# A change to a kernel

A Trainium2 kernel in Tile. Each change is traced through the code before it is run; then its result is given, and at the end why.

## The inputs

From the reference program:

~~~python
D_MODEL = 1024
BATCH = 1
SEQ = 512
DEPTH = 2
DEC_BATCH = 1
DEC_SEQ = 512
PAST_LEN = 128
N_META = 16
MLA_HEADS = 16
MLA_Q_LORA = 768
MLA_KV_LORA = 256
MLA_D_NOPE = 64
MLA_D_ROPE = 32
MLA_D_V = 64
MLA_SCALE = (MLA_D_NOPE + MLA_D_ROPE) ** -0.5
ROPE_BASE = 10000.0
Q_BLOCK = 128
HG_HEADS = 8
HG_D_K = 128
HG_D_V = D_MODEL // HG_HEADS
HG_HK = HG_HEADS * HG_D_K
HG_HV = HG_HEADS * HG_D_V
HG_CHUNK = 64
D_FF = 2816
CONV_WIDTH = 3
ALPHA = (2 * DEPTH) ** 0.25
BETA = (8 * DEPTH) ** -0.25
EPS = 1e-6
N_MLA_LAYERS = (DEPTH + 1) // 2
N_HGRN_LAYERS = DEPTH // 2
kernel_name = "hybrid_mla_hgrn2_convffn_encoder"
_drawn_inputs = setup_inputs
def setup_inputs(seed: int = 0) -> dict:
    key = jax.random.key(seed)
    ks = jax.random.split(key, 24)
    f32 = jnp.float32
    def nrm(k, shape, fan_in, scale=1.0):
        return jax.random.normal(k, shape, f32) * (scale * fan_in ** -0.5)
    def gain(k, shape):
        return 1.0 + 0.02 * jax.random.normal(k, shape, f32)
    NA, NB = N_MLA_LAYERS, N_HGRN_LAYERS
    return {
        "x_prompt": jax.random.normal(ks[0], (BATCH, SEQ, D_MODEL), f32),
        "x_sample": jax.random.normal(ks[1], (DEC_BATCH, DEC_SEQ, D_MODEL), f32),
        "meta_tokens": jax.random.normal(ks[2], (N_META, D_MODEL), f32),
        "mla_w_in": nrm(ks[3], (NA, D_MODEL, MLA_Q_LORA + MLA_KV_LORA + MLA_D_ROPE), D_MODEL),
        "mla_q_norm": gain(ks[4], (NA, MLA_Q_LORA)),
        "mla_kv_norm": gain(ks[5], (NA, MLA_KV_LORA)),
        "mla_w_uq": nrm(ks[6], (NA, MLA_Q_LORA, MLA_HEADS * (MLA_D_NOPE + MLA_D_ROPE)), MLA_Q_LORA),
        "mla_w_ukv": nrm(ks[7], (NA, MLA_KV_LORA, MLA_HEADS * (MLA_D_NOPE + MLA_D_V)), MLA_KV_LORA),
        "mla_w_o": nrm(ks[8], (NA, MLA_HEADS * MLA_D_V, D_MODEL), MLA_HEADS * MLA_D_V, BETA),
        "hgrn_w_in": nrm(ks[9], (NB, D_MODEL, 3 * HG_HK + 2 * HG_HV), D_MODEL),
        "hgrn_lower_bound": 0.1 * jax.random.normal(ks[10], (2, DEPTH, HG_HK), f32),
        "hgrn_o_norm": gain(ks[11], (NB, HG_HV)),
        "hgrn_w_o": nrm(ks[12], (NB, HG_HV, D_MODEL), HG_HV, BETA),
        "ffn_w_up": nrm(ks[13], (DEPTH, D_MODEL, 2 * D_FF), D_MODEL),
        "ffn_conv_w": nrm(ks[14], (DEPTH, CONV_WIDTH, 2 * D_FF), CONV_WIDTH),
        "ffn_conv_b": 0.02 * jax.random.normal(ks[15], (DEPTH, 2 * D_FF), f32),
        "ffn_w_down": nrm(ks[16], (DEPTH, D_FF, D_MODEL), D_FF, BETA),
        "ln_gain": gain(ks[17], (DEPTH, 2, D_MODEL)),
        "ln_bias": 0.02 * jax.random.normal(ks[18], (DEPTH, 2, D_MODEL), f32),
    }
def setup_inputs(seed=0):
    import zlib
    import numpy as np
    out = dict(_drawn_inputs(seed))
    spreads = {}
    factors = {'meta_tokens': 4.173,
     'mla_q_norm': 8.0,
     'mla_kv_norm': 8.0,
     'hgrn_lower_bound': 3.116,
     'hgrn_o_norm': 8.0,
     'ffn_conv_b': 6.282}
    for name, (base, spread) in spreads.items():
        noise = np.random.default_rng([zlib.crc32(name.encode()), seed]).standard_normal(out[name].shape)
        drawn = base * np.exp(spread * noise) if base else spread * noise
        out[name] = __import__('jax').numpy.asarray(drawn.astype(out[name].dtype))
    for name, factor in factors.items():
        out[name] = (out[name] * factor).astype(out[name].dtype)
    return out
~~~

## The kernel

This version passes the check below. Parts that the changes do not touch are left out, as marked.

~~~python
import math
from collections import deque
from contextlib import ExitStack
import numpy as np
import concourse.bass as bass
import concourse.tile as tile
from concourse import mybir
from concourse._compat import with_exitstack
F32 = mybir.dt.float32
F32R = mybir.dt.float32r
I32 = mybir.dt.int32
AF = mybir.ActivationFunctionType
ALU = mybir.AluOpType
AX = mybir.AxisListType
PSUM = bass.MemoryType.PSUM
D = 1024
META = 16
T = 528
HT = T // 2
NK = D // 128
DFF = 2816
NJ = DFF // 128
HEADS = 16
HG = 8
QL = 768
KVL = 256
EPS = 1e-6
ALPHA = 4 ** 0.25
SCALE = 96 ** -0.5
NKT = 5
PLAIN = ((0, 0), (1, 0), (7, 0), (0, 1), (7, 1))
SUMS_AT = ((1, 0), (0, 1))
LNW = 4
SKIP = 0
XB = 2
LAZY = False
LATE = ((0, 0),)
ROPE_Q = (64, 32, 96, 0)
SPARE_Q = (96, 0, 64, 32)
NPL = 3
RMSP = 1000
RMSO = ((0, 1, 2, 3, 4, 5, 6, 7), (0, 4, 1, 5, 2, 6, 3, 7))
LAG = 3
N0 = 4
LOAD0 = 9
LOADS = (0, 1, 2, 3, 4, 5, 6, 8)
DEFY = 0
MIXW = 0
ORDER = "0v1fr"
ROW_STEPS = (8, 2)
FILL_STEPS = (0, 1, 2, 5, 7, 9)
MAX_STEPS = {3: (0,), 4: (1,), 5: (2,), 6: (3,), 7: (4, 5, 6), 8: (7, 8), 9: (9,)}
LN_EXP = "natural_log_exp_and_others"
MG = ((0, 1, 2), (3, 4, 5), (6, 7))
P_QN, P_KVN, P_ON, P_LB, P_LN, P_CONV = 0, 6, 8, 16, 48, 112
P_ALL = P_CONV + 2 * 44 * 4
def down_pieces(ms):
    per = 1024 // (128 * len(ms))
    return [range(k, min(k + per, NJ)) for k in range(0, NJ, per)]
def halves(ap):
    return ap.rearrange("p (c t) -> p c t", c=2)
class Weights:
    def __init__(self, tc, pool, plan):
        self.nc = tc.nc
        self.plan = plan
        self.pool = pool
        self.raw, self.ready = deque(), deque()
        self.nd = self.ns = self.pos = 0
        self.sums = self.staging = None
        self.kept = self.last = None
        self.places, self.loaded = {}, set()
        self.shared = kept_places(plan)
    def parts(self):
        self.last = self.pool.tile([128, 2, 1024], F32R, tag="w", name="w", bufs=3)
        return self.last[:, 0], self.last[:, 1]
    @staticmethod
    def columns(key, aps):
        if key[0] == "mix":
            return 512 if key[3] == 3 else 1024
        return math.prod(aps[0].shape) // 128
    def split(self, src, n, engine):
        h, l = self.parts()
        self.nc.scalar.copy(h[:, :n], src)
        engine.tensor_tensor(l[:, :n], src, h[:, :n].bitcast(F32), op=ALU.subtract)
        return h, l
    def split_parts(self, srcs, engine):
        h, l = self.parts()
        for i, src in enumerate(srcs):
            cs = slice(512 * i, 512 * i + 512)
            self.nc.scalar.copy(h[:, cs], src)
            engine.tensor_tensor(l[:, cs], src, h[:, cs].bitcast(F32), op=ALU.subtract)
        return h, l
    def _load(self):
        raws = []
        key, aps = self.plan[self.nd]
        place = piece_place(key)
        for ap in () if place in self.loaded else aps:
            r = self.pool.tile([128, 1024], F32, tag="wraw", name="wraw", bufs=3)
            if len(ap.shape) == 3:
                m, _, c = ap.shape
                dst, ap = r[:, : m * c].rearrange("p (m c) -> p m c", m=m), ap.rearrange("m p c -> p m c")
            else:
                dst = r[:, : ap.shape[-1]]
            self.nc.sync.dma_start(dst, ap)
            raws.append(r)
        self.raw.append(raws)
        if place in self.shared:
            self.loaded.add(place)
        self.nd += 1
    def _split(self):
        key, aps = self.plan[self.ns]
        raws = self.raw.popleft()
        place = piece_place(key)
        if place in self.places:
            parts = self.parts()
            n = self.columns(key, aps)
            self.nc.sync.dma_start(self.last[:, :, :n].bitcast(F32), self.kept[self.places[place]][:, :, :n])
            self.ready.append(parts)
            self.ns += 1
            return
        if key[0] == "mix":
            self.ready.append(self._mix(key, raws))
        else:
            n = math.prod(aps[0].shape) // 128
            on_dve = key[0] in ("rope", "v", "rows") or key[0] == "up" and (key[2] == 0 or key[3] in (0, 1, NJ + 2)) or key[0] == "down" and (self.ns % 2 or key[1:4] in ((1, 1, 2), (1, 1, 3)))
            self.ready.append(self.split(raws[0][:, :n], n, self.nc.vector if on_dve else self.nc.gpsimd))
        if place in self.shared:
            n = self.columns(key, aps)
            self.places[place] = len(self.places)
            self.nc.sync.dma_start(self.kept[self.places[place]][:, :, :n], self.last[:, :, :n].bitcast(F32))
        self.ns += 1
    def _mix(self, key, raws):
        nc = self.nc
        i, place = key[3], key[1] == "h"
        if i == 0:
            self.sums = raws
            return self.split(raws[0], 1024, nc.vector if place else nc.vector)
        if i == 1:
            v, g = self.sums
            a11, a12, a21, a22 = v[:, :512], v[:, 512:], g[:, :512], g[:, 512:]
            s1 = self.staging()[:, :512]
            s2, s3, s4 = (a11, a21, a12) if place else (self.staging()[:, :512] for _ in range(3))
            nc.gpsimd.tensor_tensor(s1, a21, a22, op=ALU.add)
            nc.gpsimd.tensor_tensor(s3, a11, a21, op=ALU.subtract)
            nc.gpsimd.tensor_tensor(s2, s1, a11, op=ALU.subtract)
            nc.gpsimd.tensor_tensor(s4, a12, s2, op=ALU.subtract)
            self.sums = (s2, s1), (s3, s4), (a22,)
        return self.split_parts(self.sums[i - 1], nc.gpsimd if i in ((2,) if place else (2,)) else nc.vector)
    def get(self, key):
        assert self.plan[self.pos][0] == key, (self.plan[self.pos][0], key)
        last = len(self.plan)
        while self.ns < min(self.pos + 2, last):
            while self.nd < min(self.ns + 2, last):
                self._load()
            self._split()
        while self.nd < min(self.ns + 2, last):
            self._load()
        self.pos += 1
        return self.ready.popleft()
def attention_fill(p):
    n = p + 1
    if n == HEADS:
        return []
    s, i = divmod(n, HEADS // 2)
    out = [("pair", s, i)]
    if p % 2 == 0:
        n += 1
        if n < HEADS:
            out.append(("rope", n // 8, n % 8 // 2))
    else:
        out.append(("v", s, i // 2))
    return out
FIRST_FILL = {4: ("rope", 0, 0), 5: ("pair", 0, 0), 8: ("v", 0, 0)}
IN_ORDER = (tuple(range(9)), (8,) + tuple(range(8)))
FIRST_ROWS = ((0,), (1,), (2, 3), (4, 5), (6, 7))
def hgrn_units():
    return [(h, s) for s in range(2) for h in range(HG)]
def hgrn_order():
    out = []
    for h, s in hgrn_units():
        out.append(("p", h, s))
        if h % 2 == ((h // 2, s) in LATE):
            out.append(("v", h // 2, s))
    return out
def mixed(h, s):
    return (h, s) not in PLAIN
def piece_place(key):
    kind = key[0]
    if kind == "mix":
        return ("mix", key[2][1], key[2][3], key[3]) if key[1] == "h" else None
    if kind == "p":
        return "p", key[1], key[3]
    if kind == "v":
        return ("v", key[1], key[3]) if len(key) == 4 else ("av", key[2])
    if kind == "in":
        return "in", key[2]
    if kind in ("rope", "pair"):
        return kind, *key[2:]
    if kind in ("wo", "up"):
        return kind, key[1], key[3]
    return None
def kept_places(plan):
    places = [piece_place(key) for key, _ in plan]
    return {p for p in places if p and places.count(p) > 1}
def weight_plan(a):
    plan = []
    def add(key, *aps):
        plan.append((key, aps))
    def fill(f):
        kind, s, i = f
        if kind == "rope":
            add(f, a["w_uqr"][i])
        elif kind == "pair":
            add(f + ("q",), a["w_uqn"][i])
            add(f + ("k",), a["w_uk"][i])
        else:
            add(f, a["w_uv"][i])
    def block(layer):
        def down(s, g, i):
            n = 128 * len(MG[i])
            for ks in down_pieces(MG[i]):
                add(("down", layer, s, g, ks[0]), a[f"w_dn{layer}_{i}"][:, ks[0] * n : (ks[-1] + 1) * n])
# ... lines 223 to 263 left out
    block(1)
    return plan
@with_exitstack
def tile_trunk(ctx: ExitStack, tc: tile.TileContext, a: dict, dbg=None):
# ... lines 268 to 270 left out
    def open_pool(name, bufs=1, **kw):
        cm = tc.tile_pool(name=name, bufs=bufs, reuse_waits="tile", **kw)
        return cm, cm.__enter__()
    def close(*cms):
        for cm in cms:
            cm.__exit__(None, None, None)
    dram = ctx.enter_context(tc.tile_pool(name="dram", bufs=1, space=bass.MemoryType.DRAM))
    o_dr = [dram.tile([NK, 128, T], F32, tag=f"o{i}", name=f"o_dr{i}") for i in range(4)]
    x_dr = [dram.tile([128, NK, T], F32, tag=f"x{i}", name=f"x_dr{i}") for i in range(6)]
    g_dr = [dram.tile([NJ, 128, 2, T], F32, tag=f"g{i}", name=f"g_dr{i}") for i in range(2)]
    acc_dr = dram.tile([NK + 1, 128, T], F32, tag="acc", name="acc_dr")
    const = ctx.enter_context(tc.tile_pool(name="const", bufs=1, side="left"))
    prm = const.tile([128, P_ALL], F32, name="prm")
    ones = const.tile([128, 128], F32, name="ones")
    nc.vector.memset(ones, 1.0)
    eps = const.tile([128, 1], F32, name="eps")
    nc.vector.memset(eps, EPS)
    W = Weights(tc, ctx.enter_context(tc.tile_pool(name="wts", bufs=1, side="left")), weight_plan(a))
    W.kept = dram.tile([len(W.shared), 128, 2, 1024], F32, tag="kept", name="kept_dr")
    def act_pool(s):
        cm, pool = open_pool(f"act{s}", side="right" if s else "left")
        h = pool.tile([128, NK, T], F32R, name=f"ah{s}")
        l = pool.tile([128, NK, T], F32R, name=f"al{s}")
        return cm, (h, l)
# ... lines 295 to 300 left out
    def lookup(out, src, func, **kw):
        name = {AF.Ln: LN_EXP, AF.Exp: LN_EXP, AF.Silu: "silu_and_others", AF.Sigmoid: "sigmoid_and_others"}[func]
        if name != Table.name:
            with ExitStack() as st:
                for u in Table.users[-24:]:
                    st.enter_context(tc.issue_after(u))
                Table.load = nc.scalar.preload_act_table_set(name).ins
            Table.name, Table.users = name, []
        with tc.issue_after(Table.load):
            Table.users.append(nc.scalar.activation(out, src, func, **kw).ins)
    side = deque()
    def tick():
        if side:
            gen, wait = side[0]
            if wait > 0:
                side[0][1] -= 1
                return
            try:
                side[0][1] = next(gen) or 0
            except StopIteration:
                side.popleft()
    def drain():
        while side:
            for _ in side[0][0]:
                pass
            side.popleft()
    def later(gen, wait=0):
        side.append([gen, wait])
    def split(h, l, src, eh, el):
        if eh is nc.scalar:
            nc.scalar.copy(h, src)
        else:
            eh.tensor_copy(h, src)
        el.tensor_tensor(l, src, h.bitcast(F32), op=ALU.subtract)
    def linear(ps, wh, wl, x, ks, w0=0, x0=0, c_range=(0, 1), first=True, last=True):
        xh, xl = x
        for c in c_range:
            cs = slice(c * HT, (c + 1) * HT)
            out = ps[c] if isinstance(ps, list) else ps[:, c, :HT]
            n = len(ks)
            for i, k in enumerate(ks):
                ws = slice(w0 + i * 128, w0 + (i + 1) * 128)
                mm(out, wh[:, ws], xh[:, x0 + k, cs], start=first and i == 0, stop=False)
                mm(out, wh[:, ws], xl[:, x0 + k, cs], start=False, stop=False)
                mm(out, wl[:, ws], xh[:, x0 + k, cs], start=False, stop=last and i == n - 1)
    def colsum(ps, src, t0=0):
        w = (T - t0) // 2
        for c in range(2):
            mm(ps[c][:, :w], ones, src[:, t0 + c * w : t0 + (c + 1) * w], start=True, stop=True)
    def rstd(ps, n, v, r, t, t0=0, less=None):
        w = (T - t0) // 2
        for c in range(2):
            nc.scalar.activation(
                v[:, t0 + c * w : t0 + (c + 1) * w], ps[c][:, :w], AF.Identity, bias=eps, scale=1.0 / n
            )
        v, r, t = v[:, t0:], r[:, t0:], t[:, t0:]
        if less is not None:
            nc.vector.tensor_tensor(v, v, less[:, t0:], op=ALU.subtract)
        lookup(r, v, AF.Ln)
        lookup(r, r, AF.Exp, scale=-0.5)
        newton(r, v, t)
    def newton(r, v, t):
        nc.scalar.activation(t, r, AF.Square, scale=math.sqrt(0.5))
        nc.vector.tensor_tensor(t, t, v, op=ALU.mult)
        nc.vector.scalar_tensor_tensor(r, t, 1.5, r, op0=ALU.subtract, op1=ALU.mult)
    class Psum:
        pool = cm = tiles = None
    def psum_phase(name, tiles):
        if Psum.cm:
            close(Psum.cm)
        Psum.cm, Psum.pool = open_pool(name, space=PSUM)
        Psum.tiles = tiles
    def mtile():
        return Psum.pool.tile([128, 2, 512], F32, tag="mm", name="mm", bufs=Psum.tiles)
    def bank(tag="mm1", bufs=3):
        return Psum.pool.tile([128, 512], F32, tag=tag, name=tag, bufs=bufs)
    def psum_pair():
        if not Psum.tiles:
            return [bank(), bank()]
        t = mtile()
        return [t[:, 0], t[:, 1]]
    def load_o(layer, s, ks, ring):
        for k in ks:
            r = ring("or")
            nc.sync.dma_start(r, o_dr[2 * layer + s][k])
            split(act[s][0][:, k], act[s][1][:, k], r, nc.scalar, nc.vector if k % 2 else nc.gpsimd)
    def mla():
        keep_cm, keep = open_pool("rope", side="left")
        cosT = keep.tile([128, T], F32, name="cosT")
        sinT = keep.tile([128, T], F32, name="sinT")
        ident = keep.tile([128, 128], F32, name="ident")
        kr = [keep.tile([128, T], F32, name=f"kr{s}") for s in range(2)]
        rqh, rql = (keep.tile([128, T], F32R, name=f"rq{n}") for n in "hl")
        qh, ql = ([keep.tile([128, T], F32R, name=f"{n}{j}") for j in range(4)] for n in ("qh", "ql"))
        kh, kl = ([keep.tile([128, T + 64], F32R, name=f"{n}{j}") for j in range(4)] for n in ("kh", "kl"))
        vh = [keep.tile([128, NKT - 1, 192], F32R, name=f"vh{j}") for j in range(3)]
        vl = [keep.tile([128, NKT - 1, 192], F32R, name=f"vl{j}") for j in range(3)]
        vz = [keep.tile([80, 192], F32R, name=f"vz{j}") for j in range(3)]
        def copies(t, rows, c0=16):
            return t[rows, T:].rearrange("p (a b) -> p a b", b=32)[:, :, c0 : c0 + 16]
        def split_keys(j, rows, src, eh, el):
            last = src[:, 1, HT - 16 :].unsqueeze(1).to_broadcast([rows.stop - rows.start, 2, 16])
            for h, l, x in ((halves(kh[j][rows, :T]), halves(kl[j][rows, :T]), src), (copies(kh[j], rows), copies(kl[j], rows), last)):
                (eh.copy if eh is nc.scalar else eh.tensor_copy)(h, x)
                el.tensor_tensor(l, x, h.bitcast(F32), op=ALU.subtract)
        def rope(dst, ps):
            rsw = rqh.bitcast(F32)
            nc.vector.tensor_copy(halves(dst), ps[:, :, :HT])
            nc.vector.stream_shuffle(rsw, dst, [(i + 16) % 32 for i in range(32)])
            nc.gpsimd.tensor_tensor(dst, dst, cosT, op=ALU.mult)
            nc.vector.tensor_tensor(rsw, rsw, sinT, op=ALU.mult)
            nc.vector.tensor_tensor(dst, dst, rsw, op=ALU.add)
        psum_phase("ips", 4)
        ip_cm, ip = open_pool("in", side="left")
        def load_x(s, ks):
            for k in ks:
                r = ip.tile([128, T], F32, tag="xr", name="xr", bufs=2)
                nc.scalar.dma_start(r, a["xT"][s, :, k])
                e = (nc.scalar, nc.vector) if k % 2 == 0 else (nc.vector, nc.vector if s == 0 else nc.gpsimd)
                split(act[s][0][:, k], act[s][1][:, k], r, *e)
        def rms(s, raws, ss):
            rr = []
            for i, n in enumerate((QL, KVL)):
                ps = psum_pair()
                colsum(ps, ss[i])
                r = ip.tile([128, T], F32, tag=f"r{i}", name="r")
                t = ip.tile([128, T], F32, tag="sq", name="rt", bufs=2)
# ... lines 428 to 437 left out
        def ksz(i):
            return 128 if i < NKT - 1 else T - 128 * (NKT - 1)
        def pieces(f):
# ... lines 441 to 453 left out
            elif kind == "pair":
                ja = 2 * (i % 2)
                for which, n, x0 in (("q", 6, 0), ("k", 2, 6)):
# ... lines 457 to 469 left out
                    if which == "q":
                        for j in (ja, ja + 1):
                            rows = slice(ROPE_Q[j], ROPE_Q[j] + 32)
                            spare = slice(SPARE_Q[j], SPARE_Q[j] + 1)
                            nc.sync.dma_start(qh[j][spare].bitcast(F32), ql[j][spare].bitcast(F32))
                            nc.sync.dma_start(qh[j][rows].bitcast(F32), rqh[rows].bitcast(F32))
                            nc.sync.dma_start(ql[j][rows].bitcast(F32), rql[rows].bitcast(F32))
                            if i < 2:
                                split_keys(j, rows, halves(kr[s][rows]), nc.vector, nc.gpsimd)
# ... lines 479 to 494 left out
                    def columns(t):
                        return t.rearrange("p (a b) -> p a b", b=64)[:, 0:3:2]
# ... lines 497 to 508 left out
        def score_max(u, i):
            j = u % 4
            if i == 0:
                mx[u] = keep.tile([128, NKT], F32, tag="mx", name="mx", bufs=2)
# ... lines 513 to 518 left out
            if i == NKT - 1:
                d = keep.tile([128, T], F32R, tag="dg", name="dg")
                m = mx.pop(u)
                nc.gpsimd.tensor_tensor(
                    d[:, : T - n].rearrange("p (a b) -> p a b", b=128),
# ... lines 524 to 529 left out
        def max_row(u):
            j = u % 4
            d = dg.pop(u)
            ps = mtile()
            for c in range(2):
                mm(ps[:, c, :HT], ones.bitcast(F32R), d[:, c * HT : (c + 1) * HT], start=True, stop=True)
            r = slice(SPARE_Q[j], SPARE_Q[j] + 1)
            nc.vector.tensor_copy(halves(qh[j][r]), ps[r, :, :HT])
        def first_tiles(s):
            load_x(0, range(NK))
            tiles = [mtile() for _ in range(4)]
            for ks in FIRST_ROWS:
                w = W.get(("rows", ks[0]))
                for k in ks:
                    for m, ps in enumerate(tiles):
                        w0 = (m * len(ks) + k - ks[0]) * 128
                        linear(ps, *w, act[s], (k,), w0=w0, c_range=range(2), first=k == 0, last=k == NK - 1)
            return tiles
        def fill_slots():
# ... lines 549 to 561 left out
        def first_pair(i):
            if i in FIRST_FILL:
                for _ in pieces(FIRST_FILL[i]):
                    pass
            if i in (6, 7):
                for t in range(NKT):
                    score_max(i - 6, t)
                if i == 7:
                    max_row(0)
            if i == 8:
                max_row(1)
        for s in range(2):
            raws, ss = [None] * 8, []
            for i, m in enumerate(IN_ORDER[s]):
# ... lines 576 to 592 left out
                else:
                    raw = ip.tile([128, T], F32, tag="craw", name="craw", bufs=8)
                    raws[m] = raw
                    evac = nc.vector.tensor_copy(halves(raw), ps[:, :, :HT]).ins
                    if m in (0, 6):
                        ss.append(ip.tile([128, T], F32, tag="ss", name="ss", bufs=2))
                        nc.scalar.activation(halves(ss[-1]), ps[:, :, :HT], AF.Square)
                    else:
                        sq = ip.tile([128, T], F32, tag="sq", name="sq", bufs=2)
# ... lines 602 to 620 left out
        def ring(tag):
            rows, bufs, dt = rings[tag]
            return ap.tile([rows, T], dt, tag=tag, name=tag, bufs=bufs)
        probs, outs, pairs = {}, {}, {}
        def scores(u, i):
            j = u % 4
            last = i == NKT - 1
            n = 80 if last else 128
            ks = slice(i * 128, i * 128 + n)
            ps = mtile()
# ... lines 631 to 637 left out
            ph = ring("ph")
            if last:
                lo = slice(32, 48)
                nc.scalar.copy(ph[:n], p[:n])
# ... lines 642 to 647 left out
        def values(u, i):
            s, h = divmod(u, HEADS)
            e = h % 2
            if i == 0:
                outs[u] = Psum.pool.tile([128, 2, 512], F32, tag="pv", name="pv", bufs=1)
            o = outs[u]
            slot = (u // 2) % 3
            ph, pl = probs.pop((u, i))
            vs = slice(64 * e, 64 * e + 128)
            low, rows = (slice(0, 64), slice(0, 64)) if e == 0 else (vs, slice(0, 128))
# ... lines 658 to 665 left out
            if i == NKT - 1:
# ... lines 667 to 671 left out
                nc.vector.tensor_copy(halves(op[rows]), o[rows, :, :HT])
                outs.pop(u)
                if e == 1:
                    lookup(rc, rc, AF.Exp, scale=-1.0)
                    nc.gpsimd.tensor_tensor(op, op, rc, op=ALU.mult)
                    nc.sync.dma_start(o_dr[s][h // 2], op)
                    pairs.pop(u // 2)
        pend = deque()
        for p in range(HEADS):
# ... lines 681 to 683 left out
            def fill():
                while todo:
                    if next(todo[0], "end") != "end":
                        return
                    todo.popleft()
            nxt = 2 * p + 2
            for step in range(10):
# ... lines 691 to 694 left out
                pend.append((u, i))
                ns = MAX_STEPS.get(step, ()) if p < HEADS - 1 else ()
                for what in ORDER:
                    if what == "v" and len(pend) > LAG:
# ... lines 699 to 701 left out
                    if what in "01":
                        for n in ns[:1] if what == "0" else ns[1:]:
                            score_max(nxt + n // NKT, n % NKT)
                    if what == "r" and p < HEADS - 1 and step == ROW_STEPS[0]:
# ... lines 706 to 718 left out
    def hgrn(e_cm):
        NC, SC = 8, 4
        psum_phase("hps", 0)
        f1_cm, f1 = open_pool("h1", side="right")
        def chunks(ap, n=64):
            return ap[:, META:].rearrange("p (c t) -> p c t", t=n)
        vt, vms = {}, {}
        xm = f1.tile([128, NK, 128], F32R, name="xm")
        W.staging = lambda: f1.tile([128, 512], F32, tag="s1", name="s1", bufs=1)
        def part(tag):
            return f1.tile([128, HT], F32, tag=tag, name=tag)
        def meta_cols():
            raw = staged()[:, : 2 * NK * META].rearrange("p (s k t) -> p s k t", s=2, k=NK)
            nc.vector.memset(xm.bitcast(F32), 0.0)
            for s in range(2):
                nc.sync.dma_start(raw[:, s], x_dr[2 + s][:, :, :META])
                h, l = (xm[:, :, c : c + META] for c in (32 * s, 64 + 32 * s))
                split(h, l, raw[:, s], nc.scalar, nc.vector)
        def sums(s):
            return [t.rearrange("p k (c t) -> p (k c) t", c=2) for t in act[1 - s]]
        def token_sums(s):
            th, tl = sums(s)
            for k in range(4):
                y1, y2 = staged("y1"), staged("y2")
                nc.sync.dma_start(y1, x_dr[2 + s][:, k])
                nc.sync.dma_start(y2, x_dr[2 + s][:, 4 + k])
                b11, b12, b21, b22 = y1[:, :HT], y1[:, HT:], y2[:, :HT], y2[:, HT:]
                nc.vector.tensor_tensor(b11, b12, b11, op=ALU.subtract)
# ... lines 747 to 753 left out
        def staged(name="xr"):
            return f1.tile([128, T], F32, tag="xr", name=name, bufs=XB)
        def load_x1():
            for k in range(NK):
                r = staged()
                nc.sync.dma_start(r, x_dr[3][:, k])
                split(act[1][0][:, k], act[1][1][:, k], r, nc.scalar, nc.vector if k % 2 else nc.gpsimd)
        def values(hp, s):
            ws = [W.get(("v", hp, s, p)) for p in range(2)]
            v = vt[hp, s] = f1.tile([128, SC, 256], F32, tag="v", name="v", bufs=2)
# ... lines 764 to 777 left out
        def meta_values(hp, s, ws):
# ... lines 779 to 784 left out
            for q in range(2):
                vm = f1.tile([META, 256], F32, tag=f"vm{q}", name="vm", bufs=4 if q else 2)
# ... lines 787 to 791 left out
        def project(h, s):
            z = [f1.tile([128, T], F32, tag=f"z{i}", name=f"z{i}", bufs=2) for i in range(4)]
# ... lines 794 to 808 left out
            def get(i):
                return W.get(("mix", "h", ("p", h, s, p), i))
# ... lines 811 to 852 left out
        def gates(h, s):
            z = zs.pop((h, s))
            gg = wk.tile([128, T], F32, tag="gg", name="gg", bufs=2)
            b, ke, qe, kd, qd, qo = ([None, None] for _ in range(6))
            def tl(tag, d, shape=(128, T), bufs=1):
                return wk.tile(list(shape), F32, tag=f"{tag}{d}", name=f"{tag}{d}", bufs=bufs)
# ... lines 859 to 865 left out
            head, tail, dc = (wk.tile([128, 18], F32, tag=n, name=n) for n in ("head", "tail", "dc"))
# ... lines 867 to 898 left out
            def firsts(t):
                return t.rearrange("p (d j) -> p d j", j=9)[:, :, 0:8:2]
            def seconds(t):
                return t[:, 1:15].rearrange("p (d j) -> p d j", j=7)[:, :, 0:7:2]
            def small(name, n, bufs=1):
                return wk.tile([128, n], F32, tag=name, name=name, bufs=bufs)
# ... lines 905 to 924 left out
        def core(h, s):
            ke, qe, kd, qd, qo, dt, gg = ops.pop((h, s))
            v, vm = vt[h // 2, s], vms[h // 2, s]
            hc = slice(128 * (h % 2), 128 * (h % 2) + 128)
            tk = lambda c: slice(META + 128 * c, META + 128 * (c + 1))
            ob = Psum.pool.tile([128, 2, 512], F32, tag="o", name="o", bufs=1)
            om, um = ob[:, 1, :META], ob[:, 1, 128:256]
            kT = []
            for d in range(2):
                pt = bank("a", 3)
                t = wk.tile([128, SC, 128], F32, tag=f"kT{d}", name=f"kT{d}")
                cs = range(3) if d == 0 else range(SC)
                for c in cs:
                    nc.tensor.transpose(pt[:, c * 128 : c * 128 + 128], ke[d][:, tk(c)], ident)
                if d == 0:
                    nc.tensor.transpose(pt[:META, 384:512], ke[d][:, :META], ident)
                n = len(cs) * 128
                nc.scalar.copy(t.rearrange("p c t -> p (c t)")[:, :n], pt[:, :n])
                if d == 0:
# ... lines 944 to 970 left out
            at = wk.tile([128, SC, 128], F32, tag="at", name="at")
            nc.vector.tensor_tensor(at, am[0], am[1], op=ALU.add)
            atm = wk.tile([META, META], F32, tag="atm", name="atm")
            nc.gpsimd.tensor_tensor(atm, amm[0], amm[1], op=ALU.add)
            sf = wk.tile([128, SC, 128], F32, tag="sf", name="sf")
            sb = wk.tile([128, SC, 128], F32, tag="sb", name="sb")
# ... lines 977 to 1003 left out
            sq = wk.tile([128, T], F32, tag="sq", name="sq")
# ... lines 1005 to 1010 left out
            r = wk.tile([128, T], F32, tag="r", name="r")
            t = wk.tile([128, T], F32, tag="m", name="rt")
# ... lines 1013 to 1018 left out
            if s == 0 or h < HG - 2:
                nc.sync.dma_start(o_dr[2 + s][h], ot)
            else:
                split(act[s][0][:, h], act[s][1][:, h], ot, nc.scalar, nc.vector)
        def project_out():
            t = [f1.tile([128, T], F32, tag=f"z{i}", name=f"w{i}", bufs=2) for i in range(4)]
            for m in range(NK):
                xr, acc = t[m % 2], t[2 + m % 2]
                nc.sync.dma_start(xr, x_dr[2][:, m])
                wh, wl = W.get(("wo", 1, 0, m))
                for c in range(2):
# ... lines 1030 to 1036 left out
                if m == 0:
                    s1 = f1.tile([128, T], F32, tag="z3", name="ws", bufs=2)
                    nc.gpsimd.tensor_copy(s1, acc)
                else:
                    nc.vector.tensor_tensor(s1, s1, acc, op=ALU.add)
                nc.sync.dma_start(acc_dr[m], acc)
                yield
            nc.sync.dma_start(acc_dr[NK], s1)
        gens = []
        def step():
            tick()
            for g in gens:
                next(g, None)
        def finish():
            for g in gens:
                for _ in g:
                    pass
            gens.clear()
        l = prm[:, P_LB : P_LB + 32].rearrange("p (d e h) -> p d e h", d=2, e=2)
        lb = f1.tile([128, 2, NK], F32, name="lb")
        c1 = f1.tile([128, 2, NK], F32, name="c1")
        pr = f1.tile([128, 2, 2, NK], F32, name="pr")
# ... lines 1059 to 1079 left out
        ident = keep.tile([128, 128], F32, name="hident")
        nc.gpsimd.dma_start(ident, a["ident"])
        tri = keep.tile([128, 2, 128], I32, name="tri")
        nc.gpsimd.dma_start(tri, a["tri"])
        ends = keep.tile([128, T + 1], F32, name="ends")
# ... lines 1085 to 1088 left out
        am = [keep.tile([128, SC, 128], F32, name=f"am{d}") for d in range(2)]
        amm = [keep.tile([META, META], F32, name=f"amm{d}") for d in range(2)]
# ... lines 1091 to 1126 left out
    def mean_tiles(tp):
        return 3 if tp.name.startswith("c") else 1
    def mean(s1, n, tp, t0=0):
        ps = psum_pair()
        colsum(ps, s1, t0)
        w = (T - t0) // 2
        mu = tp.tile([128, T], F32, tag="mu", name="mu", bufs=mean_tiles(tp))
        for c in range(2):
            nc.scalar.activation(mu[:, t0 + c * w : t0 + (c + 1) * w], ps[c][:, :w], AF.Copy, scale=1.0 / n)
        return mu
    def shift(acc, s1, tp, t0=0):
        mu = mean(s1, 128 * len(acc), tp, t0)
        q = tp.tile([128, T], F32, tag="s2", name="q", bufs=1)
        for k, x in enumerate(acc):
            nc.vector.tensor_tensor(x[:, t0:], x[:, t0:], mu[:, t0:], op=ALU.subtract)
            add_square(q, x, k == 0, tp, t0)
        return mu, q
    def add_square(q, x, first, tp, t0=0):
        sq = q if first else tp.tile([128, T], F32, tag="t", name="sq")
        nc.scalar.activation(sq[:, t0:], x[:, t0:], AF.Square)
        if not first:
            nc.gpsimd.tensor_tensor(q[:, t0:], q[:, t0:], sq[:, t0:], op=ALU.add)
    def layer_norm(s, acc, s1, tp, layer, which, dest, save=None, q=None):
        base = P_LN + (layer * 2 + which) * 16
        t0 = META if dest == "out" else 0
        mu, less = mean(s1, D, tp, t0), None
        if q is None:
            ss = [tp.tile([128, T], F32, tag="s1", name="ss", bufs=2), None]
            for k in range(NK):
                ak = acc[k][:, t0:]
                nc.vector.tensor_tensor(ak, ak, mu[:, t0:], op=ALU.subtract)
                if k == 0:
                    sq = ss[0]
                elif k == 1:
                    sq = ss[1] = tp.tile([128, T], F32, tag="s2", name="s2", bufs=1)
                else:
                    sq = tp.tile([128, T], F32, tag="t", name="sq")
                nc.scalar.activation(sq[:, t0:], ak, AF.Square)
                if k > 1:
                    e = nc.vector if k % 2 == 0 else nc.gpsimd
                    e.tensor_tensor(ss[k % 2][:, t0:], ss[k % 2][:, t0:], sq[:, t0:], op=ALU.add)
            q, s2 = ss
            nc.vector.tensor_tensor(q[:, t0:], q[:, t0:], s2[:, t0:], op=ALU.add)
            yield 2 if dest == "mix" else LNW
        else:
            less = tp.tile([128, T], F32, tag="t", name="less")
            nc.scalar.activation(less[:, t0:], mu[:, t0:], AF.Square)
        ps = psum_pair()
        colsum(ps, q, t0)
        r = tp.tile([128, T], F32, tag="mu", name="r", bufs=mean_tiles(tp))
        t = tp.tile([128, T], F32, tag="t", name="rt")
        rstd(ps, D, q, r, t, t0, less)
        if less is not None:
            for k in range(NK):
                e = nc.vector if k in (1, 4, 6) else nc.gpsimd
                e.tensor_tensor(acc[k][:, t0:], acc[k][:, t0:], mu[:, t0:], op=ALU.subtract)
        xh, xl = act[s]
        for k in range(NK):
            y = acc[k]
            nc.vector.scalar_tensor_tensor(
                y[:, t0:], y[:, t0:], prm[:, base + k : base + k + 1], r[:, t0:], op0=ALU.mult, op1=ALU.mult
            )
            nc.scalar.activation(y[:, t0:], y[:, t0:], AF.Identity, bias=prm[:, base + 8 + k : base + 9 + k])
            if dest == "out":
                nc.sync.dma_start(a["y"][s, :, k], y[:, t0:])
                continue
            if dest == "mix" or s == 0:
                split(xh[:, k], xl[:, k], y, nc.scalar, nc.gpsimd if k % 2 else nc.vector)
            nc.sync.dma_start(save[:, k], y)
        yield
    def mixes(y1, y2, k, tmix, tp):
        th, tl = tmix
        b11, b12, b21, b22 = y1[:, :HT], y1[:, HT:], y2[:, :HT], y2[:, HT:]
        m = tp.tile([128, T], F32, tag="t", name="t12")
        m3 = tp.tile([128, T], F32, tag="t", name="t3")
        nc.vector.tensor_tensor(m[:, :HT], b12, b11, op=ALU.subtract)
        nc.vector.tensor_tensor(m[:, HT:], b22, m[:, :HT], op=ALU.subtract)
        nc.gpsimd.tensor_tensor(m3[:, :HT], b22, b12, op=ALU.subtract)
        split(th[:, k, :2], tl[:, k, :2], halves(m), nc.scalar, nc.vector)
        split(th[:, k, 2], tl[:, k, 2], m3[:, :HT], nc.scalar, nc.gpsimd if k % 2 else nc.vector)
    def last_mix(s, tmix, tp):
        th, tl = tmix
        xh, xl = act[s]
        for k in range(4):
            m = tp.tile([128, T], F32, tag="t", name="t4")
            nc.vector.tensor_tensor(m[:, :HT], xh[:, 4 + k, :HT].bitcast(F32), th[:, k, 1].bitcast(F32), op=ALU.subtract)
            nc.gpsimd.tensor_tensor(m[:, HT:], xl[:, 4 + k, :HT].bitcast(F32), tl[:, k, 1].bitcast(F32), op=ALU.subtract)
            nc.vector.tensor_tensor(m[:, :HT], m[:, :HT], m[:, HT:], op=ALU.add)
            split(xh[:, k, HT:], xl[:, k, HT:], m[:, :HT], nc.scalar, nc.vector)
    def add_sum(s1, acc, m, t0=0):
        if m == 1:
            nc.gpsimd.tensor_tensor(s1[:, t0:], acc[0][:, t0:], acc[1][:, t0:], op=ALU.add)
        elif m > 1:
            nc.vector.tensor_tensor(s1[:, t0:], s1[:, t0:], acc[m][:, t0:], op=ALU.add)
    def mlp_block(layer, dest):
        src = (lambda s, m: a["xT"][s, :, m]) if layer == 0 else (lambda s, m: x_dr[2 + s][:, m])
        mid = x_dr[4 * layer : 4 * layer + 2]
        psum_phase(f"fps{layer}", 4)
        def mix_tiles(s):
            cm, pool = open_pool(f"mix{layer}{s}", side="right")
            return cm, [pool.tile([128, 4, 3, HT], F32R, name=f"t{n}{s}") for n in "hl"]
        started = {}
        def outputs(layer, s, m):
            if m > 1:
                wh, wl = W.get(("wo", layer, s, m))
                ps = mtile()
                linear(ps, wh, wl, act[s], range(NK))
                return ps
            if m == 0:
                for i in range(2):
                    started[i] = mtile(), W.get(("wo", layer, s, i))
                    ps, w = started[i]
                    linear(ps, *w, act[s], range(NK - 1), last=False)
            ps, w = started.pop(m)
            linear(ps, *w, act[s], range(NK - 1, NK), w0=(NK - 1) * 128, first=False)
            return ps
# ... lines 1243 to 1245 left out
        W.staging = lambda: stp.tile([128, T], F32, tag="gr", name="gr", bufs=4)
# ... lines 1247 to 1249 left out
        for s in range(2):
            acc = []
            s1 = cp.tile([128, T], F32, tag="s1", name="s1", bufs=2)
            given = layer == 1 and s == 0
            q, n0 = None, N0 if s == 0 else NK
            if given:
                nc.sync.dma_start(s1, acc_dr[NK])
            for m in range(NK):
                if given:
                    acc.append(acc_pool.tile([128, T], F32, tag=f"acc{m}", name=f"acc{m}", bufs=1))
                    nc.sync.dma_start(acc[m], acc_dr[m])
                    continue
                xr = cp.tile([128, T], F32, tag="xr", name="xr", bufs=3)
                nc.sync.dma_start(xr, src(s, m))
                ps = outputs(layer, s, m)
                if m == n0:
                    mu, q = shift(acc, s1, cp)
                    s1 = cp.tile([128, T], F32, tag="s1", name="s1", bufs=2)
                acc.append((cp if s else acc_pool).tile([128, T], F32, tag=f"acc{m}", name=f"acc{m}", bufs=1))
# ... lines 1269 to 1280 left out
            if s:
                drain()
            later(layer_norm(s, acc, s1, cp, layer, 0, "mix", mid[s], q), 1 if given else 0)
        def all_mixes():
            for s in range(2):
                for k in range(4):
                    mixes(accs[s][k], accs[s][4 + k], k, tmix[s], cp)
                    yield DEFY
                if s == 0:
                    close(acc_cm)
                    mix_cm[1], tmix[1] = mix_tiles(1)
        later(all_mixes(), MIXW)
        def conv(c, u, m):
            pc = P_CONV + (layer * 44 + m) * 4
            col = lambda i: prm[:, pc + i : pc + i + 1]
            nc.scalar.activation(c, u[..., 1 : T + 1], AF.Identity, bias=col(3), scale=col(1))
            nc.vector.scalar_tensor_tensor(c, u[..., 0:T], col(0), c, op0=ALU.mult, op1=ALU.add)
            nc.vector.scalar_tensor_tensor(c, u[..., 2 : T + 2], col(2), c, op0=ALU.mult, op1=ALU.add)
        for s in range(2):
            for j in range(NPL):
                cs = []
                pair = []
                for m in (j, NJ + j) if s == 1 and j == 0 else ():
                    pair.append((mtile(), *W.get(("up", layer, s, m))))
                for k in range(NK) if pair else ():
                    for ps, wh, wl in pair:
                        linear(ps, wh, wl, act[s], (k,), w0=128 * k, c_range=range(2), first=k == 0, last=k == NK - 1)
                for m in (j, NJ + j):
                    if pair:
                        ps = pair[m // NJ][0]
                    else:
                        wh, wl = W.get(("up", layer, s, m))
                        ps = mtile()
                        linear(ps, wh, wl, act[s], range(NK))
                    u = cp.tile([128, T + 2], F32, tag="u", name="u", bufs=2)
                    nc.gpsimd.memset(u[:, 0 : T + 2 : T + 1], 0.0)
                    nc.scalar.copy(halves(u[:, 1 : T + 1]), ps[:, :, :HT])
                    c = cp.tile([128, T], F32, tag="xr", name="c", bufs=3)
                    conv(c, u, m)
                    cs.append(c)
                    tick()
                lookup(cs[1], cs[1], AF.Silu)
                nc.gpsimd.tensor_tensor(cs[0], cs[0], cs[1], op=ALU.mult)
                nc.sync.dma_start(g_dr[layer][j, :, s], cs[0])
            if s == 0:
                drain()
                if f"h{layer}" in dbg:
                    for q in range(2):
                        nc.sync.dma_start(dbg[f"h{layer}"][q], act[q][0].bitcast(F32))
            last_mix(s, tmix[s], cp)
        close(c_cm)
        d_cm, dp = open_pool(f"d{layer}", side="left")
        def gated():
            return [dp.tile([128, 2, T], F32, tag=f"c{half}", name="c", bufs=2 - half) for half in range(2)]
        first = gated()
        us = [dp.tile([128, 2, T + 2], F32, name=f"u{i}") for i in range(2)]
        for u in us:
            nc.gpsimd.memset(u[:, :, 0 : T + 2 : T + 1], 0.0)
        def product(w, w0, block):
            wh, wl = w
            ps = mtile()
            for s in range(2):
                xh, xl = act[s]
                th, tl = tmix[s]
                for k in range(4):
                    if isinstance(block, int):
                        bh, bl = th[:, k, block], tl[:, k, block]
                    else:
                        k0, c0 = block
                        bh, bl = xh[:, k0 + k, c0 : c0 + HT], xl[:, k0 + k, c0 : c0 + HT]
                    ws = slice(w0 + 128 * k, w0 + 128 * k + 128)
                    out = ps[:, s, :HT]
                    mm(out, wh[:, ws], bh, start=k == 0, stop=False)
                    mm(out, wh[:, ws], bl, start=False, stop=False)
                    mm(out, wl[:, ws], bh, start=False, stop=k == 3)
            return ps[:, :, :HT]
        def part(tag):
            return dp.tile([128, 2, HT], F32, tag=tag, name=tag)
        for j in range(NPL, NJ):
            uv, ug = us
            lo, hi = slice(1, 1 + HT), slice(1 + HT, 1 + T)
            w = W.get(("mix", layer, j, 0))
            p1 = product(w, 0, (0, 0))
            e1, u2, u3, e5 = part("e1"), part("u2"), part("u3"), part("e5")
            nc.scalar.copy(e1, p1)
            p2 = product(w, 512, (4, 0))
            nc.vector.tensor_tensor(uv[:, :, lo], e1, p2, op=ALU.add)
# ... lines 1368 to 1381 left out
            nc.vector.tensor_tensor(ug[:, :, lo], u3, p4, op=ALU.add)
            cs = first if j == NPL else gated()
            for half in range(2):
                conv(cs[half], us[half], j + half * NJ)
            lookup(cs[1], cs[1], AF.Silu)
            nc.vector.tensor_tensor(cs[0], cs[0], cs[1], op=ALU.mult)
            nc.sync.dma_start(g_dr[layer][j], cs[0])
        close(d_cm, mix_cm[1], mix_cm[0], act_cm[1])
        g2_cm, g2 = open_pool(f"g2{layer}", side="right")
        g1_cm, g1 = open_pool(f"g1{layer}", side="right")
        e_cm, ep = open_pool(f"e{layer}", bufs=3, side="left")
        out = x_dr[2:4]
        t0 = META if dest == "out" else 0
        wd = (T - t0) // 2
        gs = {}
        def load_g(s, k):
            r = W.staging()
            nc.sync.dma_start(r[:, t0:], g_dr[layer][k, :, s, t0:])
            gp = g1 if k < NJ - NK else g2
            h = gp.tile([128, T], F32R, tag=f"gh{k}", name=f"gh{k}")
            l = gp.tile([128, T], F32R, tag=f"gl{k}", name=f"gl{k}")
            split(h[:, t0:], l[:, t0:], r[:, t0:], nc.scalar, nc.gpsimd if k % 2 else nc.vector)
            gs[s, k] = h, l
        def last_group(acc, s1):
# ... lines 1406 to 1410 left out
            for m in ms:
                xr.append(ep.tile([128, T], F32, tag="xr", name="xr", bufs=2))
                nc.sync.dma_start(xr[-1][:, t0:], mid[1][:, m, t0:])
            qs = []
            def shift_first():
                mu, q = shift(acc[:n0], s1, ep, t0)
                qs.append(q)
                for x in xr:
                    nc.vector.scalar_tensor_tensor(
                        x[:, t0:], x[:, t0:], ALPHA, mu[:, t0:], op0=ALU.mult, op1=ALU.subtract
                    )
                yield
            def finish(c, ps):
                h, q = half[c], qs[0]
                def pair():
                    t = W.staging()
                    return t[:, :wd], t[:, wd : 2 * wd]
# ... lines 1428 to 1453 left out
                for k in range(NK):
# ... lines 1455 to 1457 left out
                    odd = nc.scalar if c and k > 3 else nc.gpsimd
                    (odd if k % 2 else nc.sync).dma_start(a["y"][1, :, k, c * wd : (c + 1) * wd], y)
                yield
            n = len(ms) * 128
            starts = {ks[0] for ks in down_pieces(ms)}
            later(shift_first(), 1)
            for m in ms:
                acc[m] = ep.tile([128, T], F32, tag="acc", name="acc", bufs=9)
# ... lines 1466 to 1482 left out
        for s in range(2):
            acc = [None] * NK
            s1 = ep.tile([128, T], F32, tag="s1", name="s1", bufs=2)
            for g, ms in enumerate(MG):
                if g == 2 and s == 1 and dest == "out":
                    last_group(acc, s1)
                    close(g1_cm, g2_cm)
# ... lines 1490 to 1493 left out
                for k in range(NJ):
# ... lines 1495 to 1500 left out
                    for i in range(len(ms)):
                        ws = slice((k - k0) * n + i * 128, (k - k0) * n + i * 128 + 128)
                        for c in range(2):
                            cs = slice(t0 + c * wd, t0 + (c + 1) * wd)
                            o = pss[i][:, c, :wd]
                            mm(o, wh[:, ws], gh[:, cs], start=k == 0, stop=False)
                            mm(o, wh[:, ws], gl[:, cs], start=False, stop=False)
                            mm(o, wl[:, ws], gh[:, cs], start=False, stop=k == NJ - 1)
                    if k % 2:
                        tick()
                for i, m in enumerate(ms):
                    xr = ep.tile([128, T], F32, tag="xr", name="xr", bufs=2)
                    nc.sync.dma_start(xr[:, t0:], mid[s][:, m, t0:])
                    acc[m] = ep.tile([128, T], F32, tag="acc", name="acc", bufs=9)
                    nc.vector.scalar_tensor_tensor(
# ... lines 1516 to 1518 left out
            if s == 1:
                drain()
                close(g1_cm, g2_cm)
                act_cm[1], act[1] = act_pool(1)
            later(layer_norm(s, acc, s1, ep, layer, 1, dest, out[s]), 1)
        return e_cm, st_cm
    mla()
    cm = mlp_block(0, "hgrn")
    if "stop" in dbg:
        drain()
        for q in range(2):
            nc.sync.dma_start(dbg["h2"][q], act[q][0].bitcast(F32))
        close(*cm, Psum.cm, act_cm[1], act_cm[0])
        return
# ... lines 1533 to 1536 left out
def _mtiles(w, order=None):
    k, m = w.shape
    return np.ascontiguousarray(w.reshape(k // 128, 128, m // 128, 128).transpose(2, 1, 0, 3).reshape(m // 128, 128, k))
def _cols(v):
    return np.asarray(v).reshape(-1, 128).T
def _host_inputs(i):
# ... lines 1543 to 1578 left out
    out["rope"] = np.stack([np.tile(np.concatenate([cos, cos], 0), (4, 1)), np.tile(np.concatenate([-sin, sin], 0), (4, 1))]).astype(np.float32)
# ... lines 1580 to 1583 left out
def kernel(**inputs):
    import concourse.bacc as _bacc
    from concourse.bass_utils import run_bass_kernel_spmd as _run
    arrays = _host_inputs(inputs)
    nc = _bacc.Bacc("TRN2", target_bir_lowering=False, num_devices=1)
    args = {n: nc.dram_tensor(n, v.shape, mybir.dt.from_np(v.dtype), kind="ExternalInput").ap() for n, v in arrays.items()}
    args["y"] = nc.dram_tensor("y", (2, 128, NK, T - META), F32, kind="ExternalOutput").ap()
    with tile.TileContext(nc) as tc:
        tile_trunk(tc, args)
    y = _run(nc, [arrays], core_ids=[0]).results[0]["y"]
    y = np.ascontiguousarray(y.transpose(0, 3, 2, 1).reshape(2, 1, T - META, D))
    return y[0], y[1]
~~~

## The check

Each version is built for the chip and then run in the instruction-level simulator with its race detector on. The run must end, and the outputs must be finite and agree with the reference within bounds. A version can fail by a data race, a semaphore race, a deadlock, NaN or inf, wrong values, a read of memory that it has not written, or a refusal by the build. The simulator fills memory that was never written with NaN and refuses most reads of bytes that still belong to an earlier tile. Tile gives a tile its slot at its first write; tiles of one tag take their slots in the order in which the code first writes them, while other ready work may be reordered; a deadlock over slots is found when the kernel is built.

## Change 1, to the kernel above

~~~diff
--- before.py
+++ after.py
@@ -68,6 +68,7 @@
         self.nd = self.ns = self.pos = 0
         self.sums = self.staging = None
         self.kept = self.last = None
+        self.stores = {}
         self.places, self.loaded = {}, set()
         self.shared = kept_places(plan)
     def parts(self):
@@ -127,7 +128,7 @@
         if place in self.shared:
             n = self.columns(key, aps)
             self.places[place] = len(self.places)
-            self.nc.sync.dma_start(self.kept[self.places[place]][:, :, :n], self.last[:, :, :n].bitcast(F32))
+            self.stores[self.ns] = self.kept[self.places[place]][:, :, :n], self.last[:, :, :n].bitcast(F32)
         self.ns += 1
     def _mix(self, key, raws):
         nc = self.nc
@@ -155,6 +156,8 @@
             self._split()
         while self.nd < min(self.ns + 2, last):
             self._load()
+        if self.pos in self.stores:
+            self.nc.sync.dma_start(*self.stores.pop(self.pos))
         self.pos += 1
         return self.ready.popleft()
 def attention_fill(p):
@@ -1192,7 +1195,8 @@
                 continue
             if dest == "mix" or s == 0:
                 split(xh[:, k], xl[:, k], y, nc.scalar, nc.gpsimd if k % 2 else nc.vector)
-            nc.sync.dma_start(save[:, k], y)
+        for k in range(NK) if dest != "out" else ():
+            nc.sync.dma_start(save[:, k], acc[k])
         yield
     def mixes(y1, y2, k, tmix, tp):
         th, tl = tmix
@@ -1321,7 +1325,7 @@
                     tick()
                 lookup(cs[1], cs[1], AF.Silu)
                 nc.gpsimd.tensor_tensor(cs[0], cs[0], cs[1], op=ALU.mult)
-                nc.sync.dma_start(g_dr[layer][j, :, s], cs[0])
+                nc.gpsimd.dma_start(g_dr[layer][j, :, s], cs[0])
             if s == 0:
                 drain()
                 if f"h{layer}" in dbg:
~~~

### Trace

1. The diff, hunk by hunk.
   - `self.stores = {}` adds a dictionary.
   - In `_split`, the `dma_start` into `kept` becomes a record under index `self.ns`. It names the `kept` place and the `w` tile (tag `w`, 3 slots).
   - `get` issues the recorded store for `self.pos`, after its split loop and before `self.pos += 1`.
   - In `layer_norm`, the `save` stores move out of the k loop into a second loop over `acc[k]`.
   - The first-phase `g_dr[layer][j, :, s]` store moves from `nc.sync` to `nc.gpsimd`.

2. Does the recorded AP still name the right tile? `self.last` is evaluated at record time, and `_split` makes a fresh tile for each piece, so the tuple holds piece n's own tile. `self.ns` is read before its increment, so the key is n, and `get` number n pops it.

3. Does the slot of piece n survive until its store? `get(n-1)` splits piece n and `get(n)` splits piece n+1. With three slots, n+1 can take the slot of n-2. Piece n's slot is held until the last access to its tile has finished, the store traced in `get(n)` included. Slot reuse is therefore ordered behind the store.

4. Does a reload from `kept` still follow its store? `_split` sets `self.places[place]` at split time, and a later piece with that place runs `dma_start(self.last..., self.kept[self.places[place]]...)` at its own split. In `get(n)`, `while self.ns < min(self.pos + 2, last)` splits n+1 first, and only then is the store of n issued. At distance d between two uses, the reload is traced in `get(n+d-1)`. For d of 2 or more, that call comes after `get(n)`. For d = 1, the reload is traced in the same call, ahead of the store.

5. Which places repeat at distance 1?
   - `up`: layer s=0 runs m = 0, 22, 1, 23, 2, 24, then s=1 runs the same list, so the distance is 6.
   - `wo` in layer 0: m = 0..7 for s=0 and then s=1, distance 8.
   - `p`, `v` and `mix` in the hgrn part: `hgrn_units` has s outermost, so the uses are many pieces apart.
   - `rope`, `pair` and `av`: the two uses are about eight head pairs apart.
   - `in`: the place is `("in", key[2])`, the chunk m without s. `IN_ORDER` is `(tuple(range(9)), (8,) + tuple(range(8)))`. Sequence 0 ends on m = 8 and sequence 1 starts on m = 8.

6. Can anything lie between those two `in` pieces? `weight_plan` is partly left out, so its body is not seen. `FIRST_FILL` is keyed 4, 5 and 8, and its pieces `("rope", 0, 0)` and `("pair", 0, 0)` need sequence 0's normalised latents. Those exist only after sequence 0 has finished, so the fills fall inside sequence 1's loop, from position 4. The `rows` pieces come first of all, in `first_tiles`. The printed lines therefore put `("in", 0, 8)` and `("in", 1, 8)` next to each other.

7. Run the pair by hand. Let n be the index of `("in", 0, 8)`. `get(n-1)` splits it, sets `places[("in", 8)]` to some slot q, and records `stores[n]`. `get(n)` splits n+1: its place is in `self.places`, and `_load` skipped its raw data because the place is in `self.loaded`. The DMA from `kept[q]` into the new `w` tile is traced here, and the store to `kept[q]` only afterwards. Dependencies follow trace order, so the store is made to wait for the read. `kept[q]` has no earlier writer. The DMA reads DRAM that was never written, for sequence 1's rope-key weights. Before the change, the store was traced inside the split of n, ahead of this read.

8. `layer_norm`: no yield separates the two loops, and `acc[k]` is the `y` that was written, so the stores read final values before `mixes` or any later tile. `dest == "out"` gets an empty tuple.

9. The g store on `nc.gpsimd`: fp32 SBUF to fp32 DRAM, no PSUM operand and no cast. The Trainium skill's DMA page allows a plain copy from that queue. Queue order is not needed, since `load_g` reads the same DRAM tile and gets a completion wait through Tile.

10. Weighing: only the deferred store is at fault. On every schedule, the reload of `("in", 8)` for sequence 1 precedes the only write of its `kept` place. The remaining doubt is the unseen plan body. The forecast is a read of memory never written, which would surface as NaN in sequence 1's keys if not refused at the read.

Verdict before the run: it reads memory that it has not written, or goes out of bounds (chance of passing: 10 in 100).

### Result

The version produced NaN or inf.

~~~text
NonfiniteError: kept_dr_81 has 262144 nan elements, 100%
~~~

## Trying a fix

Step 7 already found this: the reload of ("in", 1, 8) is traced before the store of ("in", 0, 8). The 262144 NaN elements reported for kept_dr_81, 100%, are 128 × 2 × 1024, one whole place of kept. A repair that keeps the adjacent reload must trace that store before it.

~~~diff
--- before.py
+++ after.py
@@ -116,4 +116,6 @@
             parts = self.parts()
             n = self.columns(key, aps)
+            if self.ns - 1 in self.stores:
+                self.nc.sync.dma_start(*self.stores.pop(self.ns - 1))
             self.nc.sync.dma_start(self.last[:, :, :n].bitcast(F32), self.kept[self.places[place]][:, :, :n])
             self.ready.append(parts)
~~~

Before a reload at index ns, the pending store of ns - 1 is now traced, so an adjacent reload gets a dependency on it. At distance two or more, get has already traced the store. The recorded slices hold the earlier piece's own w tile, and pop prevents a second store. No tile or slot is added. The remaining risk is a fault hidden behind the NaN, in the save stores or the moved g store; both look ordered by Tile. Chance of passing: 90 in 100.

The patched version passed the check.

The run confirms that a store traced before the adjacent reload clears the NaN; the patched version was not run on a chip. The patch cures the fault and keeps the stores deferred to `get`. Its test `self.ns - 1 in self.stores` does not compare places, so it moves any pending store of the piece just before a reload ahead of that reload, within the same `get`. By the printed loops this also takes in, for example, the store of `("up", layer, 0, 24)` before the reload of `("up", layer, 1, 0)`, which the cure does not need. The cause states the adjacency of the two `in` pieces as fact, though it rests on left-out lines of `weight_plan`. The moved `save` and g stores passed only together with the rest.

## Why change 1 failed

The deciding rule comes from the code: a place marked in `places` must have its store traced before any reload, because Tile orders accesses as traced. `_load` also skips the raw data for such a piece, since the place is in `loaded`, so `kept` is its only source. In the original kernel the store was traced in `_split` itself, in the same call that marked the place. A chip would be harmed: the weights would be whatever that DRAM held.

The trace in hindsight. Step 7 decided it. Steps 5 and 6 rest on the left-out body of `weight_plan` for adjacency, and on partly left-out loop code; the result supports the adjacency without naming the pair. The forecast's class was a never-written read. The run reported it as NaN, which step 10 allowed for. Steps 8 and 9, the moved `save` stores and the g store on `nc.gpsimd`, are settled for the check because the patched version passed with both.

To carry over. When a cache store is deferred while its entry is already marked present, find the shortest distance between two uses of one entry and check that the deferred store is still issued before that reload, here at distance one.
